# A change to a kernel

A Trainium2 kernel in raw Bass. Each change is traced through the code before it is run; then its result is given, and at the end why.

## The inputs

From the reference program:

~~~python
D_MODEL = 1024
BATCH = 1
SEQ = 256
DEPTH = 1
CHUNK = 64
D_CONV = D_MODEL
CONV_WIDTH = 31
D_SGU = D_MODEL
SGU_BLOCK = 128
SGU_GROUPS = 8
SGU_GROUP_DIM = D_SGU // SGU_GROUPS
D_IN = 2 * D_CONV + 2 * D_SGU + 2 * D_MODEL
SPLITS = (D_CONV, 2 * D_CONV, 2 * D_CONV + 2 * D_SGU, 2 * D_CONV + 2 * D_SGU + D_MODEL)
N_EXPERTS = 32
TOP_K = 4
D_EXPERT = D_MODEL
SWIGLU_LIMIT = 7.0
SWIGLU_ALPHA = 1.702
MOE_BLOCK = 128
LN_EPS = 1e-5
DEEPNORM_ALPHA = float((2 * DEPTH) ** 0.25)
DEEPNORM_BETA = float((8 * DEPTH) ** -0.25)
RET_WIDTH = D_MODEL
RET_HEADS = 8
RET_HEAD_DIM = RET_WIDTH // RET_HEADS
RET_CHUNK = 128
ROPE_BASE = 10000.0
LRU_WIDTH = D_MODEL
LRU_BLOCKS = 8
LRU_BLOCK_DIM = LRU_WIDTH // LRU_BLOCKS
LRU_C = 8.0
CONV_WIDTH_2 = 4
MIX_WIDTH = RET_WIDTH + LRU_WIDTH
IN_SPLITS = (RET_WIDTH, 2 * RET_WIDTH, 3 * RET_WIDTH, 4 * RET_WIDTH, 4 * RET_WIDTH + LRU_WIDTH)
IN_WIDTH = 4 * RET_WIDTH + 2 * LRU_WIDTH
NORM_EPS = 1e-6
DEPTH_3 = 2
N_MIXERS = 2
def setup_inputs(seed=0):
    out = dict(first_inputs(seed))
    for name, value in second_inputs(seed + 1).items():
        if name != "x":
            out[name + "_2"] = value
    for name, value in third_inputs(seed + 2).items():
        if name != "x":
            out[name + "_3"] = value
    return out
def setup_inputs(seed=0):
    import zlib
    import numpy as np
    out = dict(_drawn_inputs(seed))
    spreads = {}
    factors = {'b_in': 6.262,
     'conv_b': 8.0,
     'ln_a_g': 7.749,
     'ln_a_b': 8.0,
     'b_a': 8.0,
     'ln_v_g': 8.0,
     'ln_v_b': 8.0,
     'b_s': 4.489,
     'b_b': 8.0,
     'b_out': 3.607,
     'b_router': 7.708,
     'b_gu': 5.667,
     'b_dn': 8.0,
     'conv_b_2': 2.85,
     'gate_a_b_2': 33.825,
     'gate_x_b_2': 8.0,
     'gla_norm_3': 5.39,
     'gla_head_gain_3': 37.019,
     's5_norm_3': 48.888,
     's5_lam_re_3': 64.0,
     's5_lam_im_3': 32.232,
     's5_log_dt_3': 32.832,
     's5_b_re_3': 45.808,
     's5_b_im_3': 45.088,
     's5_c_re_3': 44.368,
     's5_c_im_3': 45.592,
     's5_b_glu_3': 59.282,
     'final_norm_3': 30.79}
    for name, (base, spread) in spreads.items():
        noise = np.random.default_rng([zlib.crc32(name.encode()), seed]).standard_normal(out[name].shape)
        drawn = base * np.exp(spread * noise) if base else spread * noise
        out[name] = __import__('jax').numpy.asarray(drawn.astype(out[name].dtype))
    for name, factor in factors.items():
        out[name] = (out[name] * factor).astype(out[name].dtype)
    return out
~~~

## The kernel

This version passes the check below. Parts that the changes do not touch are left out, as marked.

~~~python
from contextlib import ExitStack
import numpy as np
import concourse.bass as bass
from concourse import mybir
F32 = mybir.dt.float32
I32 = mybir.dt.int32
U32 = mybir.dt.uint32
ALU = mybir.AluOpType
ACT = mybir.ActivationFunctionType
P = 128
T = 256
TT = T // P
D = 1024
KT = D // P
# ... lines 15 to 18 left out
CONV1, CONV2 = 31, 4
# ... lines 20 to 24 left out
LN_EPS, RMS_EPS = 1e-5, 1e-6
# ... lines 26 to 41 left out
R_CW2, R_CB2, R_GAB, R_GXB, R_LAM, R_BG, R_GLU = 40, 72, 80, 88, 96, 104, 108
# ... lines 43 to 77 left out
def plan():
    units = []
    def add(name, kind, mat, cols, rows=1):
        units.append((name, kind, [(mat, r * D, c) for c in cols for r in range(rows)]))
# ... lines 82 to 88 left out
    for n, base in (("v", 3), ("u", 2), ("ga", 4), ("gb", 5)):
        for i in range(2):
            add(f"{n}{i}", "row", "w_in", [base * D + i * CH])
    for i in range(2):
        add(f"wb{i}", "row", "w_b", [i * CH])
    mod("g1", 2)
    for i in range(2):
        add(f"wa{i}", "row", "w_a", [i * CH])
    for i in range(2):
        add(f"wo{i}", "row", "w_out", [i * CH])
    mod("sc2", 4)
# ... lines 100 to 110 stand in the diff
    add("gq", "col", "gla_w_in_3", [0])
    add("gk", "col", "gla_w_in_3", [CH])
    for i in range(4):
        add(f"gv{i}", "row", "gla_w_in_3", [D + i * CH])
    for i in range(4):
        add(f"gz{i}", "row", "gla_w_in_3", [3 * D + i * CH])
    for i in range(2):
        add(f"go{i}", "row", "gla_w_out_3", [i * CH], rows=2)
    for i in range(4):
        add(f"su{i}", "col", "s5_w_in_3", [i * CH])
# ... lines 121 to 124 left out
    for i in range(2):
        add(f"so{i}", "row", "s5_w_out_3", [i * CH], rows=2)
    return units
TRANSPOSES = [("h1", 4), ("yb", 4), ("conv", 4), ("ya", 4), ("m", 4), ("h2", 4),
              ("xn", 4), ("q", 4), ("k", 4), ("yr", 4), ("hg", 4), ("kend", 1), ("og", 8), ("hs", 4)]
FIRST_ROWS = {"wa": 1, "wo": 2, "w2o": 3, "go": 4, "so": 5}
NORMED = {"h1": 0, "h2": 2, "xn": 4, "hg": 6, "hs": 8}
HEAD_ORDER = (0, 2, 4, 5, 1, 3)
MODS = {"sc1": (0, 1), "sh1": (1, 0), "g1": (2, 2), "sc2": (3, 4), "sh2": (4, 3), "g2": (5, 5)}
VECTORS = [("b_in", 3 * D, D), ("b_in", 2 * D, D), ("ln_v_g", 0, D), ("ln_v_b", 0, D),
           ("b_in", 4 * D, D), ("b_in", 5 * D, D), ("ln_a_g", 0, D), ("ln_a_b", 0, D), ("b_b", 0, D), ("b_a", 0, D),
           ("b_out", 0, D), ("post1_g", 0, D), ("post1_b", 0, D),
           ("post2_g", 0, D), ("post2_b", 0, D), ("norm_out_g_2", 0, D),
           ("gla_norm_3", 0, D), ("gla_head_gain_3", 0, GLA_DV), ("s5_norm_3", 0, D), ("final_norm_3", 0, D)]
def build(nc, A, out):
# ... lines 140 to 142 left out
    UNIT, first_chunk, no, n = {}, {}, 0, 0
    for name, kind, chunks in units:
# ... lines 145 to 147 left out
        UNIT[name] = (no, kind, chunks, n)
        no += 1
        n += len(chunks)
    TB, n = {}, 0
    for name, banks in TRANSPOSES:
        TB[name] = n
# ... lines 154 to 156 left out
    mats["w_in_2"], mats["w_out_2"] = A["w_in_2"], A["w_out_2"]
    with ExitStack() as ctx:
# ... lines 159 to 165 left out
        X = sb("X", [P, TT, D])[:]
# ... lines 167 to 169 left out
        MV = sb("MV", [P, TT, 2])
        VE = sb("VE", [P, TT])
        SD = sb("SD", [P, TT])
        RS = sb("RS", [P, TT])
# ... lines 174 to 180 left out
        TAB2 = sb("TAB2", [P, D])
# ... lines 182 to 184 left out
        PS = ctx.enter_context(nc.psum_tensor("PS", [P, 8, CH], F32))
        def flat(i, n=1):
            return BIG[:, i * ROW:(i + n) * ROW]
        def row(i):
            return flat(i).rearrange("p (t d) -> p t d", t=TT)
# ... lines 190 to 194 left out
        def pcol(r, n=1):
            return PC[:, r // P, r % P:r % P + n]
# ... lines 197 to 199 left out
        v_used = sem("v_used")
        chunk_done = sem("chunk_done")
        unit_free = [sem("unit_free0"), sem("unit_free1")]
        tp_ready, tp_copied = sem("tp_ready"), sem("tp_copied")
        var_ready, std_ready = sem("var_ready"), sem("std_ready")
        S = {}
        def ev(name):
            if name not in S:
                S[name] = sem(name)
            return S[name]
        block = ctx.enter_context(nc.Block())
        n5 = UNIT["su0"][3]
# ... lines 212 to 220 left out
        def unit_ps(name):
            u = UNIT[name][0]
            return PS[:, 2 * (u % 2):2 * (u % 2) + 2, :]
        def wait_unit(eng, name):
            _, _, chunks, c0 = UNIT[name]
# ... lines 226 to 232 left out
        def free_unit(ins, name):
            ins.then_inc(unit_free[UNIT[name][0] % 2], 1)
        vec_at = [0]
        def vector(dve, name):
            n = vec_at[0]
            assert VECTORS[n][0] == name, (VECTORS[n], name)
            vec_at[0] += 1
            dve.wait_ge(v_landed[n % NV], 16 * (n // NV + 1))
            return V[:, n % NV, 0:VECTORS[n][2]]
        def bt(v):
            return v.unsqueeze(1).to_broadcast([P, TT, v.shape[1]])
        norms_in, norms_out, rows_in = [0, 0], [0, 0], [0, 0]
        def norm_scale(dve, src):
# ... lines 246 to 249 left out
            for t in range(TT):
                dve.bn_aggr(MV[:, t, :], ST[:, t, :])
            dve.drain()
            dve.tensor_scalar_add(VE[:], MV[:, :, 1], LN_EPS).then_inc(var_ready, 1)
            norms_in[0] += 1
            root_taken(dve)
        def tile_scale(dve, src, t):
# ... lines 257 to 259 left out
            dve.bn_aggr(MV[:, t, :], ST[:, t, :])
            dve.drain()
            dve.tensor_scalar_add(VE[:, t:t + 1], MV[:, t, 1:2], LN_EPS).then_inc(var_ready, 1)
            norms_in[0] += 1
            norms_out[0] += 1
            dve.wait_ge(std_ready, norms_out[0])
            dve.reciprocal(RS[:, t:t + 1], SD[:, t:t + 1])
            dve.drain()
        def root_taken(dve):
            norms_out[0] += 1
            dve.wait_ge(std_ready, norms_out[0])
            dve.reciprocal(RS[:], SD[:])
            dve.drain()
        def row_in(ins):
            rows_in[0] += 1
            ins.then_inc(ev("row_ready"), 1)
        def rms_scale(dve, dst, src, gain, done):
            for t in range(TT):
                norms_out[0] += 1
                dve.wait_ge(std_ready, norms_out[0])
                dve.reciprocal(RS[:, t:t + 1], SD[:, t:t + 1])
                dve.drain()
                done(dve.scalar_tensor_tensor(dst[:, t, :], src[:, t, :], RS[:, t:t + 1], gain, ALU.mult, ALU.mult))
            dve.drain()
        def act_std(act):
            norms_in[1] += 1
            act.wait_ge(var_ready, norms_in[1])
            act.activation(SD[:], VE[:], ACT.Sqrt).then_inc(std_ready, 1)
        def act_tile_std(act, t):
            norms_in[1] += 1
            act.wait_ge(var_ready, norms_in[1])
            act.activation(SD[:, t:t + 1], VE[:, t:t + 1], ACT.Sqrt).then_inc(std_ready, 1)
        def act_tile_rms(act, src, unused, t):
            rows_in[1] += 1
            act.wait_ge(ev("row_ready"), rows_in[1])
            act.activation(unused[:, t, :], src[:, t, :], ACT.Square, accum_out=VE[:, t:t + 1])
            act.drain()
            act.activation(SD[:, t:t + 1], VE[:, t:t + 1], ACT.Sqrt, scale=1.0 / D, bias=RMS_EPS).then_inc(std_ready, 1)
        def act_rms(act, src, unused):
            for t in range(TT):
                act_tile_rms(act, src, unused, t)
        def copy_columns(act, name, dst, kts=KT):
            per = kts // 4
            for b in range(TT * per):
                t, h = b // per, b % per
                act.wait_ge(tp_ready, TB[name] + b + 1)
                act.activation(dst[:, 4 * h:4 * h + 4, t * P:(t + 1) * P],
                               PS[:, 4 + (TB[name] + b) % 2, :].rearrange("p (k t) -> p k t", k=4),
                               ACT.Copy).then_inc(tp_copied, 1)
# ... lines 309 to 311 left out
        def _(sp):
# ... lines 313 to 317 left out
            for name, kind, chunks in units:
# ... lines 319 to 344 left out
                c0 = UNIT[name][3]
# ... lines 346 to 355 left out
            for t in range(TT):
                sp.wait_ge(ev("result_ready"), t + 1)
                sp.dma_start(out[0][t * P:(t + 1) * P, :], X[:, t, :]).then_inc(ev("result_stored"), 16)
# ... lines 359 to 362 left out
        BM = TAB2[0:48, CH:CH + P]
        SPREAD = TAB2[:, 0:CH].rearrange("p (q m) -> p q m", q=4)
# ... lines 365 to 368 left out
        H2, H2T = row(0), col(1)
# ... lines 370 to 411 left out
        XC, R2, I2, QT, GLC = col(8), col(9), col(1), col(1), col(7)
        XLC, Q2, K2, V2 = col(5), row(2), row(3), row(4)
        GW2 = BIG[:, 6 * ROW:7 * ROW].rearrange("p (a n o) -> p a n o", a=2, n=8)
        KT2, GR, O2, YRT = col(8), row(5), row(0), col(3)
# ... lines 416 to 460 left out
        def wait_fill_read(eng, j):
            name, h = fill[j]
            if h:
                eng.wait_ge(unit_free[UNIT[name][0] % 2], UNIT[name][0] // 2 + 1)
# ... lines 465 to 471 left out
        def _(pool):
            pool.wait_ge(ev("mod_copied"), 2)
            for n, (name, off, length) in enumerate(VECTORS):
                src = A[name] if len(A[name].shape) == 1 else A[name][0]
                if n >= NV:
                    pool.wait_ge(v_used, n - NV + 1)
                pool.dma_start(V[:, n % NV, 0:length], src[off:off + length].unsqueeze(0).to_broadcast([P, length])) \
                    .then_inc(v_landed[n % NV], 16)
                if name == "post1_b":
                    pool.wait_ge(tp_copied, TB["m"] + 4)
# ... lines 482 to 489 left out
                    pool.wait_ge(unit_free[UNIT["g2"][0] % 2], UNIT["g2"][0] // 2 + 1)
                    pool.wait_ge(ev("moe_small_landed"), 48)
                    pool.tensor_tensor(BDN, BDN, MA[0:NE], ALU.mult).then_inc(ev("exp_then_bias"), 1)
                    pool.dma_start(TAB2[:], A["norm_in_g_2"].unsqueeze(0).to_broadcast([P, D])).then_inc(ev("gain_landed"), 16)
                if name == "post2_b":
                    pool.wait_ge(ev("block1_done"), 1)
# ... lines 496 to 500 left out
                    pool.wait_ge(ev("rows_ready"), NORMED["xn"] + TT)
# ... lines 502 to 507 left out
                if name == "s5_norm_3":
                    pool.wait_ge(tp_copied, TB["og"] + 8)
# ... lines 510 to 530 left out
        def _(pe):
            def dense(name, lhs):
                u, kind, chunks, c0 = UNIT[name]
                ps = unit_ps(name)
                if u >= 2:
                    pe.wait_ge(unit_free[u % 2], u // 2)
# ... lines 537 to 557 left out
            def dense_by_rows(name, lhs, between=None):
                u, _, chunks, c0 = UNIT[name]
                ps = unit_ps(name)
                pe.wait_ge(unit_free[u % 2], u // 2)
# ... lines 562 to 575 left out
            def half_rows_of(name, t, lhs):
                u, _, _, c0 = UNIT[name]
                if t == 0:
                    pe.wait_ge(unit_free[u % 2], u // 2)
                    pe.wait_ge(w_landed[slot_no(c0)], load_count(c0))
                for k in range(KT):
                    ins = pe.matmul(unit_ps(name)[:, t, :], lhs(k)[:, t * P:(t + 1) * P], slot(c0)[:, k, :],
                                    start=k == 0, stop=k == KT - 1)
                if t == 1:
                    ins.then_inc(chunk_done, 1)
                return ins
# ... lines 587 to 625 left out
            def head_unit(name, i, ms):
                u, _, _, c0 = UNIT[name]
                ps = unit_ps(name)
                if i == 0 and ms[0] == 0:
                    pe.wait_ge(unit_free[u % 2], u // 2)
# ... lines 631 to 639 left out
            def mod_spread(name):
# ... lines 641 to 643 left out
                if u >= 2:
                    pe.wait_ge(unit_free[u % 2], u // 2)
# ... lines 646 to 649 left out
            def turn(name, tiles):
                for b, bank in enumerate(tiles):
                    n = TB[name] + b
                    if n >= 2:
                        pe.wait_ge(tp_copied, n - 1)
# ... lines 655 to 658 left out
            def rows_to_columns(name, src):
                for t in range(TT):
                    row_to_columns(name, t, src[t])
            def row_to_columns(name, t, src):
                for h in range(2):
                    n = TB[name] + 2 * t + h
                    if n >= 2:
                        pe.wait_ge(tp_copied, n - 1)
                    for j in range(4):
                        ins = pe.transpose(PS[:, 4 + n % 2, j * P:(j + 1) * P], src[:, (4 * h + j) * P:(4 * h + j + 1) * P], ident)
                    ins.then_inc(tp_ready, 1)
# ... lines 670 to 672 left out
            def columns_ready(name):
                pe.wait_ge(tp_copied, TB[name] + dict(TRANSPOSES)[name])
# ... lines 675 to 677 left out
            h1, hT = row(HN), col(HT)
            head_rows("sc1", 0)
            for t in range(TT):
                pe.wait_ge(ev("rows_ready"), NORMED["h1"] + t + 1)
                row_to_columns("h1", t, h1[:, t])
# ... lines 683 to 693 left out
            lhs = lambda k: hT[:, k, :]
            dense("ag1", lhs)
            dense("av1", lhs)
            vv = row(VV)
# ... lines 698 to 704 left out
            for n_ in ("v0", "v1", "u0", "u1", "ga0", "ga1"):
                dense(n_, lhs)
# ... lines 707 to 709 left out
            dense("gb0", lhs)
            mix(1)
            u, cv = row(U), col(CV)
            def turn_conv(t):
                for h in range(2):
                    n = TB["conv"] + 2 * t + h
                    pe.wait_ge(tp_copied, n - 1)
# ... lines 717 to 719 left out
            half_rows_of("gb1", 0, lhs)
            pe.wait_ge(ev("yb_ready"), 1)
            row_to_columns("yb", 0, u[:, 0])
            half_rows_of("gb1", 1, lhs)
            row_to_columns("yb", 1, u[:, 1])
            pe.wait_ge(tp_copied, TB["yb"] + 2)
            half_rows_of("wb0", 0, lhs)
# ... lines 727 to 729 left out
            half_rows_of("wb0", 1, lhs)
            turn_conv(1)
            dense("wb1", lhs)
# ... lines 733 to 739 left out
            ga = row(GA)
            half_rows_of("wa0", 0, lhs2)
            half_rows_of("wa1", 0, lhs2).then_inc(ev("first_rows"), 1)
            half_rows_of("wa0", 1, lhs2)
            pe.wait_ge(ev("m_ready"), 1)
            row_to_columns("m", 0, ga[:, 0])
            half_rows_of("wa1", 1, lhs2)
            pe.wait_ge(tp_copied, TB["m"] + 2)
            half_rows_of("wo0", 0, lhs)
            half_rows_of("wo1", 0, lhs).then_inc(ev("first_rows"), 1)
            pe.wait_ge(ev("m_ready"), 2)
            row_to_columns("m", 1, ga[:, 1])
            columns_ready("m")
            half_rows_of("wo0", 1, lhs)
            half_rows_of("wo1", 1, lhs)
# ... lines 755 to 760 left out
            for t in range(TT):
                pe.wait_ge(ev("rows_ready"), NORMED["h2"] + t + 1)
                row_to_columns("h2", t, H2[:, t])
            pe.wait_ge(ev("moe_small_landed"), 48)
            for t in range(TT):
                pe.wait_ge(tp_copied, TB["h2"] + 2 * t + 2)
# ... lines 767 to 778 left out
            def residual_in(q):
                for t in range(TT):
                    pe.matmul(PS[:, 4 + q, t * T:(t + 1) * T], WEIGHTED_ID, X[:, t, q * T:(q + 1) * T],
# ... lines 782 to 939 left out
            pe.wait_ge(unit_free[UNIT["g2"][0] % 2], UNIT["g2"][0] // 2 + 1)
# ... lines 941 to 947 left out
            gate_bias(0)
            turn_scatter(0)
            pe.wait_ge(ev("exp_then_bias"), 2)
            for q in range(4):
                bias_sum(q)
            with pe.Fori(0, NE) as e:
                expert(e)
            keep_active(0, 7)
            pe.wait_ge(std_ready, 8)
# ... lines 957 to 967 stand in the diff
            for g in range(8):
                if g >= 2:
                    pe.wait_ge(ev("gates_read"), g - 1)
                for j in range(2):
                    n_ = 2 * (g % 4) + j
                    ins = pe.matmul(PS[:, 6 + g % 2, j * T:(j + 1) * T], GW2[:, g // 4, n_, :], XC[:, n_, :], start=True, stop=True)
                ins.then_inc(ev("gates_done"), 1)
            for n_ in ("k20", "k21", "v20", "v21", "gr0", "gr1"):
                dense(n_, lhs)
# ... lines 977 to 1012 left out
            for t in range(TT):
                pe.wait_ge(ev("rows_ready"), NORMED["hg"] + t + 1)
                row_to_columns("hg", t, row(9)[:, t])
# ... lines 1016 to 1020 left out
            dense("gq", lhs)
# ... lines 1022 to 1026 left out
            dense("gk", lhs)
            dense("gv0", lhs)
            dense("gv1", lhs)
# ... lines 1030 to 1040 left out
            dense("gv2", lhs)
            dense("gv3", lhs)
# ... lines 1043 to 1046 left out
            for h in range(GLA_H):
                u = UNIT[f"gv{h}"][0]
                pe.wait_ge(unit_free[u % 2], u // 2 + 1)
# ... lines 1050 to 1058 left out
            def turn_head(h):
                pe.wait_ge(ev("og_ready"), h + 1)
                for t in range(TT):
                    n = TB["og"] + 2 * h + t
                    pe.wait_ge(tp_copied, n - 1)
# ... lines 1064 to 1067 left out
            for i in range(4):
                dense(f"gz{i}", lhs)
# ... lines 1070 to 1090 left out
            for t in range(TT):
                pe.wait_ge(ev("rows_ready"), NORMED["hs"] + t + 1)
                row_to_columns("hs", t, HS[:, t])
            columns_ready("hs")
            for u in (UNIT["go0"][0], UNIT["go1"][0]):
                pe.wait_ge(unit_free[u % 2], u // 2 + 1)
            def fill_half(j, part):
                name, h = fill[j]
                c0 = UNIT[name][3]
# ... lines 1100 to 1105 left out
                for k in range(KT):
                    ins = pe.matmul(PS[:, bank, part * T:(part + 1) * T], slot(c0)[:, k, m * P:(m + 1) * P], lhs(k),
# ... lines 1108 to 1112 left out
            def drive(ct):
# ... lines 1114 to 1118 left out
                for h in range(2):
                    for a in range(2):
                        for q2 in range(2):
                            r = slice(64 * q2, 64 * q2 + 64)
                            ins = pe.matmul(PS[:, 2 * b + q2, (2 * h + a) * S5_N:(2 * h + a + 1) * S5_N], BTW[b][r, 2 * h + a, :],
# ... lines 1124 to 1154 left out
            def gate_part(name, ms, ks):
                u, _, chunks, c0 = UNIT[name]
# ... lines 1157 to 1169 left out
            for ct in range(S5_CT + 1):
# ... lines 1171 to 1184 left out
                if ct == S5_CT - 2:
                    u, _, chunks, c0 = UNIT["sg0"]
                    pe.wait_ge(unit_free[u % 2], u // 2)
# ... lines 1188 to 1202 left out
        def _(act):
            act.dma_start(PC[:], A["k_params"].rearrange("p (a r) -> p a r", a=5)).then_inc(param_landed, 16)
            act.dma_start(BM, A["b_mod"][0].rearrange("(r q) -> r q", q=P)).then_inc(param_landed, 16)
            act.dma_start(X, A["x"][0].rearrange("(t p) d -> p t d", p=P)).then_inc(x_landed, 16)
# ... lines 1207 to 1210 left out
            act.activation(pcol(R_C, 8), pcol(R_C, 8), ACT.Silu).then_inc(ev("silu_c_ready"), 1)
            act_std(act)
# ... lines 1213 to 1226 left out
            for i in range(2):
                name = f"ag{i}"
                wait_unit(act, name)
                for m in range(4):
                    k = 4 * i + m
                    ins = act.activation(sg[:, k, :], unit_ps(name)[:, m // 2, (m % 2) * T:(m % 2 + 1) * T], ACT.Sigmoid,
                                         bias=pcol(R_AG + k))
# ... lines 1234 to 1237 left out
            act.activation(row(VV), row(VV), ACT.Gelu).then_inc(ev("branch_active"), 1)
            act.wait_ge(ev("branch_raw"), 2)
            act.activation(row(U), row(U), ACT.Gelu).then_inc(ev("branch_active"), 1)
            act_std(act)
            act.wait_ge(ev("branch_raw"), 3)
            act.activation(row(GA), row(GA), ACT.Sigmoid).then_inc(ev("branch_active"), 1)
            copy_columns(act, "yb", col(HT))
            act.wait_ge(ev("branch_raw"), 4)
            act.activation(row(GB), row(GB), ACT.Sigmoid).then_inc(ev("branch_active"), 1)
            act.wait_ge(ev("mix_done"), 2)
            vv = row(VV)
            for b in range(4):
                act.wait_ge(tp_ready, TB["conv"] + b + 1)
                ins = act.activation(vv[:, b // 2, (b % 2) * CH:(b % 2 + 1) * CH], PS[:, 4 + (TB["conv"] + b) % 2, :], ACT.Copy)
                ins.then_inc(tp_copied, 1)
            act_std(act)
# ... lines 1254 to 1260 left out
            act_tile_std(act, 0)
            act_tile_std(act, 0)
            act_tile_std(act, 1)
            copy_mod("sc2")
            act_tile_std(act, 1)
            copy_mod("sh2")
            act.activation(LS[:, 0], pcol(R_LAM, 8), ACT.Abs)
# ... lines 1268 to 1278 left out
            gain = mod_ps("g2")
            act.activation(mod_view(MA)[0:NE], gain[0:NE], ACT.Copy)
            for q in range(4):
                r = slice(XBLK * q, XBLK * (q + 1))
                act.activation(GAIN_Q[r].rearrange("p (q c) -> p q c", q=2), gain[r, 2 * (q % 2):2 * (q % 2) + 2, q // 2], ACT.Copy)
            for h in range(2):
                r = slice(BLK * h, BLK * (h + 1))
                ins = act.activation(GAIN_H[r].rearrange("p (q c) -> p q c", q=4), gain[r, :, h], ACT.Copy)
# ... lines 1287 to 1307 left out
            def expert(e):
                act.wait_ge(ev("gate_clipped"), e + 1)
                act.activation(SG, GT, ACT.Sigmoid, scale=1.702).then_inc(ev("sig_gate"), 1)
                extras(e)
                copy_rows(e + 1)
                act.wait_ge(ev("act_turned"), e + 1)
                act.activation(ACTT.rearrange("p (h c) s -> p c h s", h=2),
                               PS[:, 2, :].rearrange("p (c h s) -> p c h s", c=4, h=2), ACT.Copy).then_inc(ev("actt_copied"), 1)
            copy_rows(0)
            act.wait_ge(ev("table_ready"), 1)
# ... lines 1318 to 1325 stand in the diff
            for i in range(2):
                wait_unit(act, f"xl{i}")
                ins = act.activation(XLC[:, 4 * i:4 * i + 4, :], quarter(f"xl{i}"), ACT.Copy)
                free_unit(ins, f"xl{i}")
            for i in range(2):
                wait_unit(act, f"gl{i}")
                free_unit(act.activation(GLC[:, 4 * i:4 * i + 4, :], quarter(f"gl{i}"), ACT.Silu), f"gl{i}")
            for g in range(8):
                act.wait_ge(ev("gates_done"), g + 1)
                for j in range(2):
                    n_ = 2 * (g % 4) + j
                    dst = (R2 if g < 4 else I2)[:, n_, :]
                    ins = act.activation(dst, PS[:, 6 + g % 2, j * T:(j + 1) * T], ACT.Sigmoid,
                                         bias=pcol((R_GAB if g < 4 else R_GXB) + n_))
# ... lines 1340 to 1342 left out
            for k in range(KT):
                act.activation(XC[:, k, :], R2[:, k, :], ACT.Exp, scale=LS[:, 4, k:k + 1])
# ... lines 1345 to 1360 left out
            act.sem_inc(ev("v_ready"), 1)
# ... lines 1362 to 1371 left out
            act_rms(act, X, row(8))
            act_rms(act, X, row(8))
# ... lines 1374 to 1392 left out
            for i in range(4):
                wait_unit(act, f"gv{i}")
                free_unit(act.activation(GV[:, :, i * CH:(i + 1) * CH], unit_ps(f"gv{i}"), ACT.Copy), f"gv{i}")
                if i == 1:
                    act.wait_ge(tp_ready, TB["kend"] + 1)
                    act.activation(KR, PS[:, 4 + TB["kend"] % 2, :], ACT.Copy).then_inc(tp_copied, 1)
# ... lines 1399 to 1405 left out
            def copy_head(h):
                for t in range(TT):
                    n = TB["og"] + 2 * h + t
                    act.wait_ge(tp_ready, n + 1)
                    act.activation(OGT[:, 4 * h:4 * h + 4, t * P:(t + 1) * P],
                                   PS[:, 4 + n % 2, :].rearrange("p (k t) -> p k t", k=4), ACT.Copy).then_inc(tp_copied, 1)
# ... lines 1412 to 1501 left out
            act_tile_rms(act, X, row(1), 0)
# ... lines 1503 to 1509 left out
            act_tile_rms(act, X, row(1), 1)
# ... lines 1511 to 1541 left out
            act.sem_inc(ev("s5_gelu"), 1)
            act.activation(Z16, Z16, ACT.Silu).then_inc(ev("z_silu"), 1)
            for i in range(4):
                wait_unit(act, f"sg{i}")
                for m in range(4):
                    ins = act.activation(G16[:, 4 * i + m, :], quarter(f"sg{i}")[:, m, :], ACT.Sigmoid, bias=pcol(R_GLU + 4 * i + m))
                free_unit(ins, f"sg{i}")
            act.activation(HSD[:, 0:8], HVE[:, 0:8], ACT.Sqrt)
            act_rms(act, X, row(9))
        @block.vector
        def _(dve):
            def rows_from(name, dst, vec, j):
                wait_unit(dve, name)
                free_unit(dve.tensor_tensor(dst[:, :, j * CH:(j + 1) * CH], unit_ps(name),
                                            bt(vec[:, j * CH:(j + 1) * CH]), ALU.add), name)
            def used(ins):
                ins.then_inc(v_used, 1)
# ... lines 1559 to 1564 left out
            dve.tensor_copy(CB, pcol(R_C, 8).unsqueeze(2).to_broadcast([P, KT, 32])).then_inc(ev("cond_ready"), 1)
            dve.wait_ge(x_landed, 16)
            h1 = row(HN)
            def modulate(dst, src, sc_name, sh_name, done):
                wait_mod(dve, sc_name)
                for t in range(TT):
                    for i in range(2):
                        ins = dve.scalar_tensor_tensor(mod_view(dst[:, t])[:, :, i], mod_view(src[:, t])[:, :, i],
                                                       MV[:, t, 0:1], mod_ps(sc_name)[:, :, i], ALU.subtract, ALU.mult)
# ... lines 1574 to 1576 left out
                for t in range(TT):
                    for i in range(2):
                        a = mod_view(dst[:, t])[:, :, i]
                        ins = dve.scalar_tensor_tensor(a, a, RS[:, t:t + 1], mod_ps(sh_name)[:, :, i], ALU.mult, ALU.add)
                    ins.then_inc(done, 1)
                dve.drain()
                dve.sem_inc(unit_free[UNIT[sh_name][0] % 2], 1)
            norm_scale(dve, X)
            for t in range(TT):
                dve.tensor_scalar(h1[:, t], X[:, t], MV[:, t, 0:1], RS[:, t:t + 1], ALU.subtract, ALU.mult) \
                    .then_inc(ev("rows_ready"), 1)
            hT = col(HT)
            dve.wait_ge(tp_copied, TB["h1"] + 4)
            for name in ("sc1", "sh1"):
                dve.sem_inc(unit_free[UNIT[name][0] % 2], 1)
# ... lines 1592 to 1604 left out
            def conv(steps):
                for step in steps:
                    for side, lag in step:
                        for k in range(4 * side, 4 * side + 4):
                            r = P + (CONV1 - 1 - lag) * KT + k
                            if lag == 0:
                                ins = dve.tensor_scalar(cv[:, k, :], ya[:, k, :], pcol(r), pcol(R_CB + k), ALU.mult, ALU.add)
                            else:
                                ins = dve.scalar_tensor_tensor(cv[:, k, lag:], ya[:, k, 0:T - lag], pcol(r), cv[:, k, lag:],
                                                               ALU.mult, ALU.add)
                        if (side, lag) == (1, CONV1 - 1):
                            ins.then_inc(ev("conv_done"), 1)
                    dve.drain()
            dve.wait_ge(tp_ready, TB["h1"] + 4)
            for i in range(2):
                name = f"av{i}"
                wait_unit(dve, name)
                dve.wait_ge(unit_free[UNIT[f"ag{i}"][0] % 2], UNIT[f"ag{i}"][0] // 2 + 1)
                for m in range(4):
                    k = 4 * i + m
                    ins = dve.scalar_tensor_tensor(ya[:, k, :], unit_ps(name)[:, m // 2, (m % 2) * T:(m % 2 + 1) * T],
                                                   pcol(R_AV + k), sg[:, k, :], ALU.add, ALU.mult)
                free_unit(ins, name)
                dve.drain()
                if i == 0:
                    conv([(0, lag)] for lag in range(CONV1 - 14))
            raw = [("v0", VV, 0), ("v1", VV, 1), ("u0", U, 0), ("u1", U, 1), ("ga0", GA, 0), ("ga1", GA, 1),
                   ("gb0", GB, 0), ("gb1", GB, 1)]
            def branch(n, j, vec):
                rows_from(raw[2 * n + j][0], row(raw[2 * n + j][1]), vec, j)
                dve.drain()
                if j == 1:
                    dve.sem_inc(v_used, 1)
                    dve.sem_inc(ev("branch_raw"), 1)
            def full_norm(dst, gname, bname, done):
                norm_scale(dve, dst)
                vec = vector(dve, gname)
                for t in range(TT):
                    ins = dve.scalar_tensor_tensor(dst[:, t, :], dst[:, t, :], MV[:, t, 0:1], vec, ALU.subtract, ALU.mult)
                used(ins)
                dve.drain()
                vec = vector(dve, bname)
                ins = [dve.scalar_tensor_tensor(dst[:, t, :], dst[:, t, :], RS[:, t:t + 1], vec, ALU.mult, ALU.add)
                       for t in range(TT)]
                if done is None:
                    for x_ in ins:
                        row_in(x_)
                    dve.drain()
                    dve.sem_inc(v_used, 1)
                    return
                used(ins[-1])
                dve.drain()
                dve.sem_inc(done, 1)
            vv, u = row(VV), row(U)
            def gate_mix(t):
                dve.wait_ge(ev("mix_done"), t + 1)
                for g in range(8):
                    ins = dve.scalar_tensor_tensor(u[:, t, g * P:(g + 1) * P], PS[:, 6 + g // 4, (g % 4) * P:(g % 4 + 1) * P],
                                                   pcol(R_BS + g), u[:, t, g * P:(g + 1) * P], ALU.add, ALU.mult)
                ins.then_inc(ev("mix_read"), 1)
            both = [[(1, lag), (0, CONV1 - 14 + lag)] for lag in range(14)]
            rest = [[(1, lag)] for lag in range(14, CONV1)]
            slots = [both[0:4], both[4:8], both[8:12], both[12:14] + rest[0:3]]
            for n in range(2):
                for j in range(2):
                    conv(slots[2 * n + j])
                    if j == 0:
                        vec = vector(dve, "b_in")
                    branch(n, j, vec)
# ... lines 1674 to 1676 left out
            vec = vector(dve, "b_in")
            branch(2, 0, vec)
            conv(rest[4:11])
            branch(2, 1, vec)
# ... lines 1681 to 1684 left out
            vec = vector(dve, "b_in")
            branch(3, 0, vec)
            gate_mix(1)
            dve.drain()
            dve.sem_inc(ev("yb_ready"), 1)
            conv(rest[16:17])
            branch(3, 1, vec)
            dve.wait_ge(tp_copied, TB["conv"] + 4)
            full_norm(vv, "ln_a_g", "ln_a_b", ev("ya_norm"))
            gb = row(GB)
            ga = row(GA)
            vec = vector(dve, "b_b")
            dve.wait_ge(ev("branch_active"), 4)
            cvr = row(CV)
            for i in range(2):
                rows_from(f"wb{i}", cvr, vec, i)
            dve.drain()
            used(dve.tensor_tensor(gb, gb, cvr, ALU.mult))
            dve.drain()
            vec = vector(dve, "b_a")
            dve.wait_ge(ev("branch_active"), 3)
            for t in range(TT):
                if t == 0:
                    dve.wait_ge(ev("first_rows"), FIRST_ROWS["wa"])
                for i in range(2):
# ... lines 1710 to 1712 left out
                    ins = dve.tensor_tensor(cvr[:, t, c], unit_ps(name)[:, t, :], vec[:, c], ALU.add)
# ... lines 1714 to 1719 left out
            dve.sem_inc(v_used, 1)
            dve.wait_ge(unit_free[UNIT["g1"][0] % 2], UNIT["g1"][0] // 2 + 1)
            vec = vector(dve, "b_out")
            used(dve.tensor_tensor(cvr[:, 0], MA, vec, ALU.mult))
            dve.drain()
            for t in range(TT):
                dve.scalar_tensor_tensor(X[:, t], X[:, t], ALPHA, cvr[:, 0], ALU.mult, ALU.add)
            gain, shift = vector(dve, "post1_g"), vector(dve, "post1_b")
            dve.drain()
            for t in range(TT):
# ... lines 1730 to 1739 left out
                dve.tensor_tensor(X[:, t], X[:, t], cvr[:, t], ALU.add)
                dve.drain()
                tile_scale(dve, X, t)
                dve.scalar_tensor_tensor(X[:, t], X[:, t], MV[:, t, 0:1], gain, ALU.subtract, ALU.mult)
                dve.drain()
                dve.scalar_tensor_tensor(X[:, t], X[:, t], RS[:, t:t + 1], shift, ALU.mult, ALU.add)
                dve.drain()
                if t == 1:
                    dve.sem_inc(v_used, 2)
                    dve.sem_inc(ev("x1_ready"), 1)
                tile_scale(dve, X, t)
            def residual(y):
                dve.scalar_tensor_tensor(X[:, 0], X[:, 0], ALPHA, y[:, 0], ALU.mult, ALU.add)
                dve.scalar_tensor_tensor(X[:, 1], X[:, 1], ALPHA, y[:, 1], ALU.mult, ALU.add)
                dve.drain()
            modulate(H2, X, "sc2", "sh2", ev("rows_ready"))
# ... lines 1756 to 1776 left out
            dve.reciprocal(ER, ES)
# ... lines 1778 to 1795 left out
            dve.sem_inc(ev("sel_ready"), 1)
# ... lines 1797 to 1883 left out
            dve.sem_inc(ev("sel_ready"), 1)
# ... lines 1885 to 1895 left out
            dve.tensor_tensor(TABI[:, 0, :], TABF[:, 1, :], nx, ALU.subtract)
            dve.tensor_copy(TABI[:, 1, :], TABF[:, 1, :])
            for j in range(6):
                dve.tensor_scalar(TABX[:, j, :], TABF[:, 1, :], 6.0, float(j + 1), ALU.mult, ALU.add)
            dve.drain()
            dve.sem_inc(ev("x_chunk_done"), 6)
            dve.sem_inc(ev("table_ready"), 1)
            one_hot_extra(0, 0)
            scatter_of(0)
            dve.wait_ge(unit_free[UNIT["g2"][0] % 2], UNIT["g2"][0] // 2 + 1)
# ... lines 1906 to 1937 stand in the diff
            dve.drain()
            dve.tensor_scalar(LS[:, 3], LS[:, 2], 0.0, None, ALU.is_equal)
            dve.drain()
            dve.tensor_tensor(LS[:, 2], LS[:, 2], LS[:, 3], ALU.add)
            dve.tensor_tensor(LS[:, 3], LS[:, 3], LS[:, 0], ALU.mult)
            dve.drain()
            dve.reciprocal(LS[:, 2], LS[:, 2])
            dve.drain()
            dve.tensor_tensor(LS[:, 1], LS[:, 1], LS[:, 2], ALU.mult)
            dve.tensor_scalar(LS[:, 4], pcol(R_LAM, 8), -1.0, 0.0, ALU.mult, ALU.max)
            dve.drain()
            dve.tensor_tensor(LS[:, 1], LS[:, 1], LS[:, 3], ALU.add)
            dve.drain()
            dve.tensor_tensor(LS[:, 1], LS[:, 1], LS[:, 4], ALU.add)
# ... lines 1952 to 1970 stand in the diff
                for t in range(TT):
                    x = unit_ps(name)[:, t, :].rearrange("p (h d) -> p h d", h=4)
                    d = dst[:, t, i * CH:(i + 1) * CH].rearrange("p (h d) -> p h d", h=4)
                    tm = V2[:, t, :].rearrange("p (a h d) -> p a h d", a=4, h=4)
                    cos = ROT[:, t, 0:64].unsqueeze(1).to_broadcast([P, 4, 64])
                    sin = ROT[:, t, 64:128].unsqueeze(1).to_broadcast([P, 4, 64])
                    dve.tensor_tensor(tm[:, 0], x[:, :, 0:64], cos, ALU.mult)
                    dve.tensor_tensor(tm[:, 1], x[:, :, 64:128], sin, ALU.mult)
                    dve.tensor_tensor(tm[:, 2], x[:, :, 0:64], sin, ALU.mult)
                    ins = dve.tensor_tensor(tm[:, 3], x[:, :, 64:128], cos, ALU.mult)
                    if t == 1:
                        free_unit(ins, name)
                    dve.drain()
                    dve.tensor_tensor(d[:, :, 0:64], tm[:, 0], tm[:, 1], ALU.subtract)
# ... lines 1985 to 1990 stand in the diff
            dve.tensor_tensor(I2, I2, XC, ALU.mult).then_inc(ev("ix_ready"), 1)
            rotary("k20", K2, 0)
            dve.wait_ge(ev("a_ready"), 1)
            dve.tensor_scalar(R2, R2, 1.0, None, ALU.min).then_inc(ev("a2_clipped"), 1)
            rotary("k21", K2, 1)
            dve.sem_inc(ev("k_ready"), 1)
            dve.wait_ge(ev("mult_ready"), 1)
            dve.tensor_tensor(I2, I2, R2, ALU.mult)
            dve.drain()
            for k in range(KT):
                dve.tensor_tensor_scan(R2[:, k, :], XC[:, k, :], I2[:, k, :], 0.0, ALU.mult, ALU.add)
# ... lines 2002 to 2023 left out
            dve.reciprocal(HRS[:], HSD[:])
            dve.drain()
            for j in range(16):
                o = O2[:, j % 2, (j // 2) * P:(j // 2 + 1) * P]
                dve.tensor_scalar(o, o, HMV[:, j, 0:1], HRS[:, j:j + 1], ALU.subtract, ALU.mult)
            dve.drain()
            dve.tensor_tensor(O2, O2, GR, ALU.mult).then_inc(ev("yr_ready"), 1)
            def add_to_x(name, between=None):
                for i in range(2):
                    if i == 0:
                        wait_unit(dve, f"{name}0")
                    for t in range(TT):
# ... lines 2036 to 2039 left out
                        xs = X[:, t, i * CH:(i + 1) * CH]
                        ins = dve.tensor_tensor(xs, xs, unit_ps(f"{name}{i}")[:, t, :], ALU.add)
                        if i == 1:
                            row_in(ins)
# ... lines 2044 to 2048 left out
                dve.sem_inc(unit_free[UNIT[f"{name}1"][0] % 2], 1)
            add_to_x("w2o")
            rms_scale(dve, X, X, vector(dve, "norm_out_g_2"), row_in)
            dve.sem_inc(v_used, 1)
            rms_scale(dve, row(9), X, vector(dve, "gla_norm_3"), row_done)
            dve.sem_inc(v_used, 1)
            dve.memset(ATT, 0.0)
            dve.wait_ge(ev("gla_gate_done"), 1)
            for h in range(GLA_H):
                ins = dve.tensor_scalar(LA[:, h, :], PS[:, 6 + h // 2, (h % 2) * T:(h % 2 + 1) * T], pcol(R_BG + h), None, ALU.add)
            ins.then_inc(ev("gate_x"), 1)
            dve.wait_ge(ev("gate_ln"), 1)
            dve.scalar_tensor_tensor(LA, LA, 0.0, BC, ALU.min, ALU.subtract)
# ... lines 2062 to 2067 left out
            for h in range(GLA_H):
                b = BC[:, h, :].rearrange("p (n c) -> p n c", c=GLA_C)
                ins = dve.tensor_tensor(LA[:, h, :].rearrange("p (n c) -> p n c", c=GLA_C),
                                        b[:, :, GLA_C - 1:GLA_C].to_broadcast([P, 4, GLA_C]), b, ALU.subtract)
# ... lines 2072 to 2108 left out
            dve.reciprocal(HRS[:, 0:8], HSD[:, 0:8])
            dve.drain()
            vec = vector(dve, "gla_head_gain_3")
            for t in range(TT):
                for h in range(GLA_H):
                    o = OG[t][:, h * GLA_DV:(h + 1) * GLA_DV]
                    j = t * GLA_H + h
                    ins = dve.scalar_tensor_tensor(o, o, HRS[:, j:j + 1], vec, ALU.mult, ALU.mult)
            used(ins)
            dve.drain()
            for h in range(GLA_H):
                u = UNIT[f"gz{h}"][0]
                dve.wait_ge(unit_free[u % 2], u // 2 + 1)
# ... lines 2122 to 2135 left out
            dve.tensor_scalar(TH, TH, MAGIC, None, ALU.subtract)
            dve.drain()
            dve.tensor_tensor(TH, xt, TH, ALU.subtract).then_inc(ev("turns_ready"), 1)
# ... lines 2139 to 2150 left out
            dve.tensor_scalar(TH2, TH2, MAGIC, None, ALU.subtract)
# ... lines 2152 to 2156 left out
            dve.tensor_tensor(TH2, t2_, TH2, ALU.subtract)
# ... lines 2158 to 2174 left out
            dve.reciprocal(m_, m_)
# ... lines 2176 to 2181 left out
            dve.tensor_tensor(CIM, CIM, a_, ALU.subtract)
# ... lines 2183 to 2198 left out
            dve.tensor_tensor(b0, b0, t2, ALU.subtract)
            dve.scalar_tensor_tensor(b1, b1, -1.0, t1, ALU.mult, ALU.subtract)
# ... lines 2201 to 2207 left out
            dve.tensor_tensor(l1, l1, t2, ALU.subtract)
# ... lines 2209 to 2214 left out
            dve.tensor_tensor(CT[:, 2], CT[:, 2], t1, ALU.subtract)
            dve.tensor_tensor(CT[:, 3], CT[:, 3], t2, ALU.add)
            dve.drain()
            dve.sem_inc(ev("coef_ready"), 1)
            def angles(ct):
                dve.wait_ge(ev("s5_rounded"), ct + 1)
                for q in range(PAIRS):
                    ins = dve.scalar_tensor_tensor(ANG[min(ct, 2)][:, q, :], iota_n, TH2[:, ct * PAIRS + q:ct * PAIRS + q + 1],
                                                   RND[min(ct, 2)][:, q, :], ALU.mult, ALU.subtract)
# ... lines 2224 to 2228 left out
            rms_scale(dve, HS, X, vector(dve, "s5_norm_3"), row_done)
            dve.sem_inc(v_used, 1)
            def turn_back(ct):
# ... lines 2232 to 2244 left out
                dve.tensor_tensor(JC, JC, IS, ALU.subtract)
# ... lines 2246 to 2248 left out
            for ct in range(S5_CT):
# ... lines 2250 to 2267 left out
                dve.tensor_tensor(PA[b], PA[b], SB[b], ALU.subtract)
# ... lines 2269 to 2272 left out
            for i in range(4):
                u = UNIT[f"sg{i}"][0]
                dve.wait_ge(unit_free[u % 2], u // 2 + 1)
# ... lines 2276 to 2278 left out
            rms_scale(dve, X, X, vector(dve, "final_norm_3"), lambda ins: ins.then_inc(ev("result_ready"), 1))
INPUTS = ["x", "c", "w_mod", "b_mod", "w_in", "b_in", "conv_w", "conv_b", "ln_a_g", "ln_a_b", "w_a", "b_a",
          "ln_v_g", "ln_v_b", "w_s", "b_s", "w_b", "b_b", "w_out", "b_out", "post1_g", "post1_b", "w_router",
          "b_router", "w_gu", "b_gu", "w_dn", "b_dn", "post2_g", "post2_b", "norm_in_g_2", "w_in_2", "conv_w_2",
# ... lines 2283 to 2288 left out
def packed(a):
# ... lines 2290 to 2298 left out
    put(0, R_CW2, a["conv_w_2"])
    put(0, R_CB2, a["conv_b_2"])
# ... lines 2301 to 2318 left out
    laid.update(constants(), k_params=packed({n: np.asarray(inputs[n]) for n in PACKED}))
# ... lines 2320 to 2333 left out
~~~

## The check

Each version is built for the chip and then run in the instruction-level simulator with its race detector on. The run must end, and the outputs must be finite and agree with the reference within bounds. A version can fail by a data race, a semaphore race, a deadlock, NaN or inf, wrong values, a read of memory that it has not written, or a refusal by the build. The simulator fills memory that was never written with NaN and refuses most reads of bytes that still belong to an earlier tile.

## Change 1, to the kernel above

~~~diff
--- before.py
+++ after.py
@@ -100,11 +100,12 @@
     mod("sh2", 3)
     mod("g2", 5)
     units.append(("moe", "moe", []))
+    add("q20", "row", "w_in_2", [0])
     for n, base in (("xl", 4), ("gl", 5)):
         for i in range(2):
             add(f"{n}{i}", "col", "w_in_2", [base * D + i * CH])
     for n, base in (("q2", 0), ("k2", 1), ("v2", 2), ("gr", 3)):
-        for i in range(2):
+        for i in range(n == "q2", 2):
             add(f"{n}{i}", "row", "w_in_2", [base * D + i * CH])
     for i in range(2):
         add(f"w2o{i}", "row", "w_out_2", [i * CH], rows=2)
@@ -957,11 +958,15 @@
             keep_active(0, 6)
             pe.wait_ge(ev("row_ready"), 1)
             keep_active(0, 4)
-            for t in range(TT):
-                pe.wait_ge(ev("rows_ready"), NORMED["xn"] + t + 1)
-                row_to_columns("xn", t, row(2)[:, t])
+            pe.wait_ge(ev("rows_ready"), NORMED["xn"] + 1)
+            row_to_columns("xn", 0, row(2)[:, 0])
+            pe.wait_ge(tp_copied, TB["xn"] + 2)
+            half_rows_of("q20", 0, lhs)
+            pe.wait_ge(ev("rows_ready"), NORMED["xn"] + 2)
+            row_to_columns("xn", 1, row(2)[:, 1])
             columns_ready("xn")
-            for n_ in ("xl0", "xl1", "gl0", "gl1", "q20", "q21"):
+            half_rows_of("q20", 1, lhs)
+            for n_ in ("xl0", "xl1", "gl0", "gl1", "q21"):
                 dense(n_, lhs)
             pe.wait_ge(ev("gate_w_landed"), 64)
             pe.wait_ge(ev("xc_ready"), 1)
@@ -1318,8 +1323,10 @@
             with act.Fori(0, NE - 1) as e:
                 expert(e)
             expert(NE - 1)
-            act_std(act)
-            act_rms(act, X, row(3))
+            act_tile_std(act, 0)
+            act_tile_rms(act, X, row(3), 0)
+            act_tile_std(act, 1)
+            act_tile_rms(act, X, row(3), 1)
             copy_columns(act, "xn", col(HT))
             def quarter(name):
                 return unit_ps(name).rearrange("p a (b t) -> p (a b) t", b=2)
@@ -1906,32 +1913,42 @@
             with dve.Fori(0, NE - 1) as e:
                 expert(e, False)
             expert(NE - 1, True)
-            for t in range(TT):
+            def moments(t):
                 for q in range(4):
                     dve.bn_stats(HST[:, 4 * t + q, :], PS[:, 4 + q, t * T:(t + 1) * T])
-            dve.drain()
-            for t in range(TT):
+                dve.drain()
                 dve.bn_aggr(MV[:, t, :], HST[:, 4 * t:4 * t + 4, :].rearrange("p q s -> p (q s)"))
-            dve.drain()
-            dve.tensor_scalar_add(VE[:], MV[:, :, 1], LN_EPS).then_inc(var_ready, 1)
-            norms_in[0] += 1
-            root_taken(dve)
-            vec = vector(dve, "post2_g").rearrange("p (q n) -> p q n", q=4)
-            for t in range(TT):
-                ins = dve.scalar_tensor_tensor(X[:, t, :].rearrange("p (q n) -> p q n", q=4), PS[:, 4:8, t * T:(t + 1) * T],
-                                               MV[:, t, 0:1], vec, ALU.subtract, ALU.mult)
-            used(ins)
-            dve.drain()
-            vec = vector(dve, "post2_b")
-            for t in range(TT):
-                row_in(dve.scalar_tensor_tensor(X[:, t, :], X[:, t, :], RS[:, t:t + 1], vec, ALU.mult, ALU.add))
-            dve.drain()
-            dve.sem_inc(v_used, 1)
-            dve.sem_inc(ev("block1_done"), 1)
+                dve.drain()
+                dve.tensor_scalar_add(VE[:, t:t + 1], MV[:, t, 1:2], LN_EPS).then_inc(var_ready, 1)
+                norms_in[0] += 1
+            gain, shift = vector(dve, "post2_g"), vector(dve, "post2_b")
+            def centred(t):
+                norms_out[0] += 1
+                dve.wait_ge(std_ready, norms_out[0])
+                dve.reciprocal(RS[:, t:t + 1], SD[:, t:t + 1])
+                dve.scalar_tensor_tensor(X[:, t, :].rearrange("p (q n) -> p q n", q=4), PS[:, 4:8, t * T:(t + 1) * T],
+                                         MV[:, t, 0:1], gain.rearrange("p (q n) -> p q n", q=4), ALU.subtract, ALU.mult)
+                dve.drain()
+                row_in(dve.scalar_tensor_tensor(X[:, t, :], X[:, t, :], RS[:, t:t + 1], shift, ALU.mult, ALU.add))
+            moments(0)
+            centred(0)
+            moments(1)
+            dve.wait_ge(ev("gain_landed"), 16)
             def row_done(ins):
                 ins.then_inc(ev("rows_ready"), 1)
-            dve.wait_ge(ev("gain_landed"), 16)
-            rms_scale(dve, row(2), X, TAB2[:], row_done)
+            def normed(t):
+                norms_out[0] += 1
+                dve.wait_ge(std_ready, norms_out[0])
+                dve.reciprocal(RS[:, t:t + 1], SD[:, t:t + 1])
+                dve.drain()
+                row_done(dve.scalar_tensor_tensor(row(2)[:, t, :], X[:, t, :], RS[:, t:t + 1], TAB2[:], ALU.mult, ALU.mult))
+                dve.drain()
+            normed(0)
+            centred(1)
+            dve.drain()
+            dve.sem_inc(v_used, 2)
+            dve.sem_inc(ev("block1_done"), 1)
+            normed(1)
             dve.wait_ge(ev("lam_ln"), 1)
             dve.tensor_scalar(LS[:, 2], LS[:, 0], 1.0, -1.0, ALU.add, ALU.add)
             dve.tensor_tensor(LS[:, 1], LS[:, 1], LS[:, 0], ALU.mult)
@@ -1952,19 +1969,6 @@
             dve.drain()
             dve.tensor_scalar(LS[:, 4], LS[:, 1], -8.0, None, ALU.mult)
             dve.tensor_scalar(LS[:, 5], LS[:, 1], -16.0, None, ALU.mult).then_inc(ev("rates_ready"), 1)
-            dve.wait_ge(unit_free[UNIT["xl0"][0] % 2], UNIT["xl0"][0] // 2 + 1)
-            dve.wait_ge(unit_free[UNIT["xl1"][0] % 2], UNIT["xl1"][0] // 2 + 1)
-            for lag in range(CONV2):
-                for k in range(KT):
-                    w_ = pcol(R_CW2 + (CONV2 - 1 - lag) * KT + k)
-                    if lag == 0:
-                        ins = dve.tensor_scalar(XC[:, k, :], XLC[:, k, :], w_, pcol(R_CB2 + k), ALU.mult, ALU.add)
-                    else:
-                        ins = dve.scalar_tensor_tensor(XC[:, k, lag:], XLC[:, k, 0:T - lag], w_, XC[:, k, lag:],
-                                                       ALU.mult, ALU.add)
-                if lag == CONV2 - 1:
-                    ins.then_inc(ev("xc_ready"), 1)
-                dve.drain()
             dve.wait_ge(ev("tables_landed"), 80)
             def rotary(name, dst, i):
                 wait_unit(dve, name)
@@ -1985,6 +1989,19 @@
                     dve.tensor_tensor(d[:, :, 64:128], tm[:, 2], tm[:, 3], ALU.add)
                     dve.drain()
             rotary("q20", Q2, 0)
+            dve.wait_ge(unit_free[UNIT["xl0"][0] % 2], UNIT["xl0"][0] // 2 + 1)
+            dve.wait_ge(unit_free[UNIT["xl1"][0] % 2], UNIT["xl1"][0] // 2 + 1)
+            for lag in range(CONV2):
+                for k in range(KT):
+                    w_ = pcol(R_CW2 + (CONV2 - 1 - lag) * KT + k)
+                    if lag == 0:
+                        ins = dve.tensor_scalar(XC[:, k, :], XLC[:, k, :], w_, pcol(R_CB2 + k), ALU.mult, ALU.add)
+                    else:
+                        ins = dve.scalar_tensor_tensor(XC[:, k, lag:], XLC[:, k, 0:T - lag], w_, XC[:, k, lag:],
+                                                       ALU.mult, ALU.add)
+                if lag == CONV2 - 1:
+                    ins.then_inc(ev("xc_ready"), 1)
+                dve.drain()
             rotary("q21", Q2, 1)
             dve.sem_inc(ev("q_ready"), 1)
             dve.wait_ge(ev("gates_read"), 8)
~~~

### Trace

1. The hunks in order.
   - plan: unit "q20" moves ahead of xl0, and the q2 loop keeps only i=1. Unit numbers, bank pairs and slots of q20, xl and gl shift.
   - PE: the two-tile "xn" transposes are split. Tile 0 is turned, then half a q20 matmul runs, then tile 1 is turned. This touches PS banks 4 + n%2, tp_ready, tp_copied, rows_ready and the unit PSUM of q20.
   - ACT: `act_std`/`act_rms` become per-tile calls on SD, VE, row(3), std_ready, var_ready and row_ready.
   - DVE: the post2 norm and the "xn" norm are interleaved by tile. This touches HST, MV, VE, RS, X, row(2), PS 4:8, V, TAB2, v_used and block1_done.
   - DVE: the width-4 convolution (XLC to XC) moves to after `rotary("q20", Q2, 0)`.

2. Unit order. The sequence is q20, xl0, xl1, gl0, gl1, q21, with q20 numbered u. PE issues q20, xl0, xl1, gl0, gl1, q21 in that order, so each wait `unit_free[u%2] >= u//2` concerns the unit two places back. Question: can xl1 wait for ever? It needs q20 freed by DVE's rotary q20, which now precedes the convolution. The convolution waits for xl0 and xl1 to be freed by ACT. xl0 needs only the previous unit, xl1 needs rotary q20, and rotary q20 needs chunk_done of q20 plus `tables_landed`. No cycle shows. Who issues the table loads is on left-out lines. q21 (u+5) needs u+3 = gl0, freed by ACT. Closed on the printed lines.

3. std_ready counting. Before this place ACT posts 1 (h1), 1 (v), 1 (conv norm) and 4 tile roots, making 7. ACT now posts std0 = 8, rms0 = 9, std1 = 10, rms1 = 11. DVE waits centred(0) = 8, normed(0) = 9, centred(1) = 10, normed(1) = 11. These match. PE's `wait_ge(std_ready, 8)` is met by std0, and `row_ready >= 1` by the first row_in.

4. var_ready and row_ready. moments(0) posts var 8 and moments(1) var 9 under the old count of 7. ACT's tile calls wait for 8 and 9. row_ready posts 1 in centred(0) and 2 in centred(1), and the two tile_rms calls wait for 1 and 2. ACT waits for row 1 before std1, and DVE produces row 1 before moments(1). There is no cycle.

5. Same-engine hazards on DVE. In centred, `reciprocal` writes RS and the next instruction does not read RS. The drain precedes the one that does. In centred(0) the last write of X[:,0] is undrained, but moments(1) drains before normed(0) reads X[:,0]. In centred(1) a drain follows before normed(1). The MV write is drained before MV[:, t, 1:2] is read. MV and VE columns are separate per t.

6. SD and VE across engines. ACT rms0 overwrites SD[:,0] after row_ready 1, and DVE's reciprocal of SD[:,0] was drained before that increment. ACT rms0 writes VE[:,0] while DVE moments(1) writes VE[:,1]. The bytes differ. For RS[:,0], normed(0)'s reciprocal comes after the drains in moments(1), past the X[:,0] read. Closed.

7. Vector slots. post2_g is number 13 and post2_b number 14, now held together. With NV = 2, post2_b needs v_used >= 13, which posts 0 to 12 give, since post1 already holds two at once. Pool issues post2_b before its own wait on block1_done, as `if name == "post2_b"` follows the dma_start. No deadlock. The final `sem_inc(v_used, 2)` keeps the total.

8. PSUM banks 4 to 7. `residual_in` starts accumulation in `PS[:, 4 + q, t * T:(t + 1) * T]`, so bank 4+q holds tile 0 in columns 0..255 and tile 1 in 256..511. DVE reads tile 1 twice: bn_stats in moments(1), and `PS[:, 4:8, t * T:(t + 1) * T]` with t=1 in centred(1).

9. The xn transposes. TB["xn"] = 6 × 4 = 24. For t=0, h=0, n=24: PE waits tp_copied >= 23 and writes `PS[:, 4 + n % 2, j * P:(j + 1) * P]`, which is bank 4, columns 0..511. For h=1, n=25: bank 5, wait tp_copied >= 24. Both waits are met by the copies through "h2", long done.

10. Question: does the remaining gate, `pe.wait_ge(ev("rows_ready"), NORMED["xn"] + 1)`, order those writes after DVE's last read of banks 4 and 5? NORMED["xn"] = 4, so the wait is for 5. That fifth increment is `row_done` inside normed(0). DVE's order is moments(0), centred(0), moments(1), normed(0), centred(1), normed(1). The increment comes before centred(1) starts. Even after it, centred(1) still has to wait std_ready 10, run its reciprocal, and read PS[:, 4:8, 256:512].

11. Could another wait hold PE? The earlier ones are std_ready 8 and row_ready 1, both met by tile 0. `keep_active(0, 4)` is only filler work and waits on nothing of tile 1 that shows. PE therefore may write columns 256..511 of banks 4 and 5 (j=2,3) while centred(1) has them to read. In the removed code both tiles' PSUM reads preceded rms_scale, hence the first rows_ready, so its wait covered all reads.

12. Bank view. The Trainium skill's PSUM page says TensorE writing and VectorE reading one bank × quadrant at the same time is a collision error, and that software must guard by bank. Here the bytes themselves overlap too, so tile 1's moe sums in banks 4 and 5 would also be replaced by transposed xn rows.

13. PE after that. `tp_copied >= 26` needs ACT's `copy_columns`, which follows `act_tile_rms(.., 1)`. That depends on DVE's centred(1), which needs nothing from PE. So no hang hides the race. half_rows_of("q20", 0) reads columns 0..127 of hT after both copies, and tile 1 after columns_ready. Both are ordered.

14. Weighing. Counts, slots and cycle checks close. The one fault is that the xn tile 0 transposes into banks 4 and 5 are unordered against centred(1)'s read of tile 1 in the same banks. It is missing from every ordering chain on every schedule, and the race detector would meet it before the resulting wrong values are compared. Forecast: data race.

Verdict before the run: it fails with a data race (chance of passing: 3 in 100).

### Result

The version failed with a data race.

~~~text
PsumBankConflict: PSUM bank conflict (core 0): DVE READ(PS) and the earlier PE WRITE(PS) both use PSUM bank 4, partitions 0-31, and nothing orders them: the earlier instruction is PE instruction #4120 and engine DVE is only synchronized with PE instructions through #4099.
Prior Instruction I-2059 :  PE Matmult out=[dt.float32@PS_set+2432:[[4096, 128], [1, 128]]] in=[dt.float32@K_set:[[1056, 128], [1, 128]], dt.float32@BIG_set+4480:[[20480, 128], [1, 128]]] start_tensor_calc=True stop_tensor_calc=True is_transpose=True tile_size=(128, 128) tile_position=(0, 0)  update:S[tp_ready]++1
Current Instruction I-6660 : DVE TensorScalarPtr out=[dt.float32@X_set+1024:[[2048, 128], [1, 1024]]] in=[dt.float32@PS_set+2304:[[4096, 128], [512, 4], [1, 256]], dt.float32@MV_set+2:[[4, 128], [1, 1]], dt.float32@V_set+1024:[[2048, 128], [1, 1024]]] op0=AluOpType.subtract reverse0=False op1=AluOpType.mult reverse1=False apply_transpose=False is_tensor_scalar_addr=False is_scalar_tensor_tensor=True is_tensor_tensor_scan=False negate_second_output=False 
~~~

## Trying a fix

Steps 8 to 12 found it: PE's write at PS+2432 is the j=3 transpose of xn tile 0 in bank 4; DVE's read from PS+2304, with MV+2, is `centred(1)`. A repair must hold PE until that read ends; `row_ready` 2, posted after its drain, does so and keeps the tile order.

~~~diff
--- before.py
+++ after.py
@@ -960,4 +960,5 @@
             keep_active(0, 4)
             pe.wait_ge(ev("rows_ready"), NORMED["xn"] + 1)
+            pe.wait_ge(ev("row_ready"), 2)
             row_to_columns("xn", 0, row(2)[:, 0])
             pe.wait_ge(tp_copied, TB["xn"] + 2)
~~~

The second `row_in` follows the drain behind the tile 1 PSUM read, so every transpose of xn comes after it. `centred(1)` needs only ACT's tenth root, which needs nothing new from PE, and the third `row_ready` increment needs later PE work, so neither a deadlock nor a miscount shows. What remains is a hidden fault in the moved q20: its weight load or `tables_landed` may depend on left-out lines. Chance of passing: 85 in 100.

The patched version passed the check.

The pass confirms that waiting for the second `row_ready` orders the xn transposes behind `centred(1)`'s PSUM read. The patch cures the fault and, in exchange, gives up the overlap of tile 0's turn with `centred(1)`; `normed(1)` may still overlap. The forecast's doubt about q20 rested on left-out lines, and the simulator reported no fault there. The patched version was not run on a chip.

## Why change 1 failed

The rule comes from the message and the Trainium skill's PSUM page: accesses by two engines to one bank × quadrant must be ordered. Before the change, both tiles' sums were read before `rms_scale` made any xn increment, so the `rows_ready` wait covered every read. The page describes a chip collision error with wrong data. Here the columns overlap too, so tile 1's sums can be overwritten. The harm on a chip depends on timing and was not run.

The trace in hindsight. The forecast of a data race was right; steps 8 to 11 decided it.

Step 2 has one false phrase: "xl0 needs only the previous unit". With q20 numbered u, xl0 is u+1 and its wait concerns u−1, the "g2" unit; its previous unit is q20. The conclusion stands. Step 1 also lists q20's bank pair among those that shift. Its unit number falls by four, so `2 * (u % 2)` is unchanged; only the pairs of xl and gl shift.

Step 7 assumed "With NV = 2" from a left-out line. The message supports it: `V_set` has a partition step of 2048, and number 13 sits at offset 1024. Step 2 rested on left-out table loads, and step 11 on the left-out body of `keep_active`. The patched version's pass settles, for the simulator, the doubts about deadlock and counts. No second fault was named.

To carry over. When a per-tile split lets PE reuse PSUM banks after the first tile's semaphore, check that every tile's last read of those banks comes before that increment, or that PE also waits for something ordered after that read, because one bank may hold columns of both tiles.
